# A change to a kernel

A Trainium2 kernel in Tile. Each change is traced through the code before it is run; then its result is given, and at the end why.

## The inputs

From the reference program:

~~~python
D_MODEL = 1024
BATCH = 1
SEQ = 256
DEPTH = 2
GRID_W = 64
CTX_LEN = 256
N_MIXERS = 2
N_ATTN_LAYERS = (DEPTH + N_MIXERS - 1) // N_MIXERS
N_LRU_LAYERS = DEPTH // N_MIXERS
HEAD_DIM = 64
N_HEADS = D_MODEL // HEAD_DIM
N_KV_HEADS = 4
GQA_GROUP = N_HEADS // N_KV_HEADS
WINDOW = 128
BLOCK = 128
ROPE_BASE = 10000.0
D_RNN = 1280
LRU_BLOCK_W = 256
N_LRU_BLOCKS = D_RNN // LRU_BLOCK_W
CONV_W = 4
CONV_LEFT = 2
LRU_C = 8.0
D_FF = 4 * D_MODEL
N_MOD = 6
EPS = 1e-6
NEG_INF = -1e30
DEPTH_2 = 1
N_Q_HEADS = 8
N_KV_HEADS_2 = 2
GQA_GROUP_2 = N_Q_HEADS // N_KV_HEADS_2
ATTN_W = N_Q_HEADS * HEAD_DIM
KV_W = N_KV_HEADS_2 * HEAD_DIM
Q_BLOCK = 128
ROPE_THETA = 10000.0
SSD_HEAD_DIM = 64
SSD_HEADS = 8
SSD_W = SSD_HEADS * SSD_HEAD_DIM
SSD_GROUPS = 2
HEADS_PER_GROUP = SSD_HEADS // SSD_GROUPS
D_STATE = 64
D_CONV = 7
CONV_CH = SSD_W + 2 * SSD_GROUPS * D_STATE
CHUNK = 128
SPLIT_SIZES = (ATTN_W, KV_W, KV_W, SSD_W, CONV_CH, 2 * SSD_HEADS, 2 * D_MODEL)
N_EXPERT_GROUPS = 4
def setup_inputs(seed=0):
    out = dict(first_inputs(seed))
    for name, value in second_inputs(seed + 1).items():
        if name != "x":
            out[name + "_2"] = value
    return out
def setup_inputs(seed=0):
    import zlib
    import numpy as np
    out = dict(_drawn_inputs(seed))
    spreads = {}
    factors = {'attn_sink': 8.0,
     'lru_conv_b': 2.769,
     'lru_b_a': 47.172,
     'lru_b_i': 23.423,
     'b_gate_2': 2.882,
     'q_norm_w_2': 8.0,
     'k_norm_w_2': 7.913,
     'conv_b_2': 3.245,
     'ssd_norm_w_2': 3.311,
     'b_router_group_2': 8.0,
     'b_router_expert_2': 20.876,
     'norm_ffn_w_2': 3.922}
    for name, (base, spread) in spreads.items():
        noise = np.random.default_rng([zlib.crc32(name.encode()), seed]).standard_normal(out[name].shape)
        drawn = base * np.exp(spread * noise) if base else spread * noise
        out[name] = __import__('jax').numpy.asarray(drawn.astype(out[name].dtype))
    for name, factor in factors.items():
        out[name] = (out[name] * factor).astype(out[name].dtype)
    return out
~~~

## The kernel

This version passes the check below. Parts that the changes do not touch are left out, as marked.

~~~python
import math
from collections import deque
from contextlib import ExitStack
import numpy as np
import concourse.bacc as _bacc
import concourse.bass as bass
import concourse.tile as _tile
from concourse import mybir
from concourse.bass_utils import run_bass_kernel_spmd as _run
F32 = mybir.dt.float32
F32R = mybir.dt.float32r
I32 = mybir.dt.int32
AF = mybir.ActivationFunctionType
OP = mybir.AluOpType
AX = mybir.AxisListType
PSUM = bass.MemoryType.PSUM
D = 1024
S = 256
KT = D // 128
EPS = 1e-6
HD = 64
GRID_W = 64
ACC, AUX = 4, 3
# ... lines 24 to 29 stand in the diff
    half = HD // 2
    row = np.repeat(np.arange(S // GRID_W, dtype=np.float32), GRID_W)
    col = np.tile(np.arange(GRID_W, dtype=np.float32), S // GRID_W)
    inv = (np.float32(10000.0) ** (-np.arange(0, half, 2, dtype=np.float32) / np.float32(half))).astype(np.float32)
    ar, ac = row[:, None] * inv[None, :], col[:, None] * inv[None, :]
    ang = np.concatenate([ar, ar, ac, ac], axis=-1)
    cos, sin = np.cos(ang).astype(np.float32), np.sin(ang).astype(np.float32)
    sign = np.where(np.arange(HD) % 32 < 16, -1.0, 1.0).astype(np.float32)
    return cos, sin * sign
def shape_constants():
    cos, sin = _rope_tables()
    r = np.arange(128)
    ident = np.eye(128, dtype=np.float32)
# ... lines 43 to 53 left out
    cst = np.concatenate([ident, slot, down, cosT, sinT, tok, m1, m0, upto, frm, behind, strict], axis=1)
    return {"cst": np.ascontiguousarray(cst, dtype=np.float32)}
CST = {"ident": (0, 128), "slot": (128, 192), "down": (192, 196)}
# ... lines 57 to 62 left out
VEC = {n: (sum(m for _, m in VECS[:i]), c) for i, (n, c) in enumerate(VECS)}
VEC_BLOCKS = -(-sum(m for _, m in VECS) // 128)
ROWS = (("attn_sink", 16), ("q_norm_w_2", 64), ("k_norm_w_2", 64), ("b_router_group_2", 4), ("b_router_expert_2", 16),
        ("dt_bias_2", 16), ("a_log_2", 16))
ROW = {n: (sum(m for _, m in ROWS[:i]), c) for i, (n, c) in enumerate(ROWS)}
ROW_N = sum(m for _, m in ROWS)
def lay_out(inputs):
    vecs = np.zeros((VEC_BLOCKS * 128, 128), np.float32)
    for n, (r, m) in VEC.items():
        v = np.asarray(inputs[n]).reshape(-1)
        if n == "d_skip_2":
            v = np.repeat(v, HD)
        vecs[r:r + m] = v.reshape(m, 128)
    rows = np.concatenate([np.asarray(inputs[n]).reshape(-1) for n, _ in ROWS])
    return {"vecs": vecs, "rows": rows}
LAID_OUT = {n for n, _ in VECS + ROWS}
class Raw:
    def __init__(self, tiles):
        self.tiles = tiles
    def __getitem__(self, key):
        _, k, *rest = key
        n = self.tiles[0].shape[1]
        i = (k.start if isinstance(k, slice) else k) // n
        k = slice(k.start - i * n, k.stop - i * n) if isinstance(k, slice) else k - i * n
        return self.tiles[i][(slice(None), k, *rest)]
class Stream:
    def __init__(self, k, split_ahead, raw_bufs, part_bufs):
        self.k, self.split_ahead = k, split_ahead
        self.raw_bufs, self.part_bufs = raw_bufs, part_bufs
# ... lines 92 to 104 stand in the diff
        t = self.k.wpool.tile([128, m, c], F32, name="wraw", tag="wraw", bufs=self.raw_bufs)
        for p, cols, ap in pieces:
            self.k.nc.sync.dma_start(t[p, :, cols] if len(pieces) > 1 else t, ap[:, k:k + m])
        tiles.append(t)
# ... lines 109 to 140 stand in the diff
        i = self.at
        assert self.plan[i][0] == name, (self.plan[i][0], name)
        split = self.plan[i][2]
# ... lines 144 to 150 stand in the diff
        return Raw(raw)
class K:
    def __init__(self, tc, es, ins):
        self.tc, self.nc, self.es, self.ins = tc, tc.nc, es, ins
# ... lines 155 to 161 stand in the diff
        self.slot = 0
        self.xs = {}
        self.pieces, self.loaded = self.expert_pieces(), deque()
        self.open = {}
        self.psum = self.opened("psum", space=PSUM)
        self.wpool = self.opened("weights", side="right")
# ... lines 168 to 171 left out
    def pool(self, name, **kw):
        return self.tc.tile_pool(name=name, bufs=1, reuse_waits="tile", **kw)
    def narrow(self):
        self.act = self.opened("act", side="right")
        self.x = self.act.tile([128, 2, D], F32, name="x")
# ... lines 177 to 182 stand in the diff
        return self.psum.tile(list(shape), F32, name=name, tag="aux", bufs=AUX)
    def consts(self):
        nc = self.nc
        self.vecs_all = self.cpool.tile([128, VEC_BLOCKS * 128], F32, name="vecs")
        self.vec = {n: self.vecs_all[:, r:r + m] for n, (r, m) in VEC.items()}
        self.c = {}
        c, c1 = self.constants(self.cpool, CST), self.constants(self.wide, CST_1)
        self.ident = self.c["ident"]
        self.row = self.cpool.tile([128, ROW_N], F32, name="rows")
        with self.pool("vstage") as pool:
# ... lines 193 to 195 left out
            for b in range(VEC_BLOCKS):
                ps = self.aux([128, 128], name="vT")
                nc.tensor.transpose(ps, stage[:, b], self.ident)
# ... lines 199 to 206 left out
    def constants(self, pool, where):
        a0, e0 = min(a for a, _ in where.values()), max(e for _, e in where.values())
# ... lines 209 to 219 left out
    def ada_setup(self):
# ... lines 221 to 228 left out
        for j in range(2):
            s = slice(j * KT, (j + 1) * KT)
# ... lines 231 to 233 left out
        self.coef = {l: self.cpool.tile([128, 4, KT, 2], F32, name=f"coef{l}") for l in range(2)}
        self.pick4 = self.cpool.tile([128, 4, 2], F32, name="pick4")
        nc.vector.tensor_copy(self.pick4, self.ident.rearrange("p (j t) -> p j t", j=4)[:, :, 0:2])
        self.pick = self.cpool.tile([128, 2], F32, name="pick")
        nc.vector.tensor_reduce(self.pick, self.ident.rearrange("p (j t) -> p t j", j=4)[:, :2], AX.X, OP.add)
    def ada_block_plan(self, k):
        self.ws.add(f"ada_b{k}", [(slice(None), slice(128 * i, 128 * i + 128),
                                    self.chunk("ada_w", 0, i * D + k * 128, 128)) for i in range(2)],
                    split=False, shape=[128, KT, 256])
    def ada_block(self, k):
        nc = self.nc
        w = self.ws.get(f"ada_b{k}")
        ps = self.psum.tile([128, 512], F32, name="ada_ps", tag="ada", bufs=1)[:, :256]
        for i in range(KT):
            j = i % 4
            nc.tensor.matmul(ps[32 * j:32 * j + 32], self.silu_c[:, i, :], w[:, i], start=i < 4, stop=i >= 4,
                             skip_group_check=True)
        return ps
    def ada_block_out(self, k, ps):
# ... lines 253 to 255 left out
        ps = self.aux([128, 2, 2], name="ada_t")
# ... lines 257 to 260 left out
        nc.vector.tensor_add(m, ps, bias.to_broadcast([128, 2, 2]))
        g = self.vec["norm_g"][:, k:k + 1]
        nc.vector.tensor_scalar(self.coef[0][:, 0, k], m[:, 1], 1.0, g, op0=OP.add, op1=OP.mult)
    def ada_plan(self, l, g, k):
        self.ws.add(f"ada{l}.{g}.{k}", self.ins["ada_w"][l, k * 128:(k + 1) * 128, g * 2048:(g + 1) * 2048]
                    .rearrange("p (j c) -> p j c", j=4), split=False)
    def ada_step(self, l, g, k):
        nc = self.nc
        w = self.ws.get(f"ada{l}.{g}.{k}")
        if k == 0:
            self.ada_ps = self.psum.tile([128, 512], F32, name="ada_ps", tag="ada", bufs=1)
        for j in range(4):
            nc.tensor.matmul(self.ada_ps[32 * j:32 * j + 32], self.silu_c[:, k], w[:, j],
                             start=k == 0, stop=k == KT - 1, skip_group_check=True)
        if k == KT - 1:
# ... lines 276 to 278 left out
            for b in range(4):
                nc.tensor.matmul(ps[:, b], sb[:, b * 128:(b + 1) * 128], self.pick4, start=True, stop=True,
                                 skip_group_check=True)
# ... lines 282 to 301 left out
    def rsqrt(self, v, n):
        y = self.small.tile([128, n], F32, name="rs_y")
        self.nc.gpsimd.tensor_tensor(y, v, self.mhalf[:, :n], op=OP.pow)
        return y
    def tmp(self, n=512, name="tmp"):
        return self.small.tile([128, n], F32, name=name, tag="tmp", bufs=TMP)
# ... lines 308 to 316 left out
        ps = self.aux([128, len(sums), nt], name="means")
# ... lines 318 to 322 left out
    def gate_rows(self, l, i):
        for t in range(self.G.shape[1]):
            for c in range(2):
                ps = self.aux()
                for k in range(4):
                    a = self.coef[l][:, i, 4 * c + k, t:t + 1].to_broadcast([128, 128])
                    self.nc.tensor.matmul(ps[:, k * 128:(k + 1) * 128], a, self.ident, start=True, stop=True,
                                          skip_group_check=True)
                self.nc.scalar.activation(self.G[:, t, c * 512:(c + 1) * 512], ps, AF.Copy)
    def y_done(self, t, i, c0, cols, y):
        nc = self.nc
        nc.scalar.activation(self.tmp(cols, "sq"), y, AF.Square, scale=D ** -0.5, accum_out=self.y_ms(t)[:, i:i + 1])
        nc.vector.tensor_mul(self.gy[:, t, c0:c0 + cols], y, self.G[:, t // 2, c0:c0 + cols])
    def y_ms(self, t):
        return self.sums[:, t, :3]
    def finish(self, t, n, out):
# ... lines 339 to 342 left out
        for c in range(2):
            d = slice(c * 512, (c + 1) * 512)
            nc.vector.scalar_tensor_tensor(out[:, d], gy[:, d], v, x[:, d], op0=OP.mult, op1=OP.add)
            nc.scalar.activation(self.tmp(512, "sq"), out[:, d], AF.Square, scale=D ** -0.5,
                                 accum_out=self.sums[:, t, 3 + c:4 + c])
        return self.inv_rms(self.sums[:, t, 3:5], 2)
    def inv_rms(self, ms, n):
        nc = self.nc
        v = self.small.tile([128, 1], F32, name="ms_eps", bufs=4)
        if n == 1:
            nc.vector.tensor_scalar(v, ms, EPS, None, op0=OP.add)
        else:
            nc.vector.tensor_scalar(v, ms[:, 0:1], ms[:, 1:2], EPS, op0=OP.add, op1=OP.add)
        if n == 3:
            nc.vector.tensor_add(v, v, ms[:, 2:3])
        y = self.small.tile([128, 1], F32, name="rms", bufs=6)
        nc.gpsimd.tensor_tensor(y, v, self.mhalf[:, :1], op=OP.pow)
        return y
    def pre(self, h, part, k, r, x, A, B):
        nc = self.nc
        a, e, i = part
        hi, lo = h
        if k % 2 == 0:
            self.xs[i] = []
            for t in range(a // 128, e // 128):
                xs = self.scratch.tile([128, 256], F32, name="xs", bufs=4)
                nc.vector.tensor_scalar(xs, x[:, t, k * 128:(k + 2) * 128], r[t], None, op0=OP.mult)
                self.xs[i].append(xs)
        ps = self.aux([128, e - a], name="hT")
        for j, xs in enumerate(self.xs[i]):
            nc.tensor.transpose(ps[:, j * 128:(j + 1) * 128], xs[:, k % 2 * 128:(k % 2 + 1) * 128], self.ident)
        if B is None:
            nc.scalar.activation(hi[:, k, a:e], ps, AF.Copy, scale=A(k, i))
            nc.vector.scalar_tensor_tensor(lo[:, k, a:e], ps, A(k, i), hi[:, k, a:e].bitcast(F32), op0=OP.mult,
                                           op1=OP.subtract)
        else:
            t = self.scratch.tile([128, e - a], F32, name="h_t", bufs=4)
            nc.scalar.activation(t, ps, AF.Identity, scale=A(k, i), bias=B(k, i))
            nc.scalar.activation(hi[:, k, a:e], t, AF.Copy)
            nc.vector.tensor_sub(lo[:, k, a:e], t, hi[:, k, a:e].bitcast(F32))
    def h_parts(self, n):
        pool = self.act if n == S else self.wide
        return [pool.tile([128, KT, n], F32R, name=f"h_{p}", tag=f"h_{p}") for p in ("hi", "lo")]
    def dense_set(self, ps, jobs, h, part, first, last):
        a, e, _ = part
        x = [lambda k, t=t: t[:, k, a:e] for t in h]
        for c in (0, 1):
            for k in range(KT // 2):
                for p, (w, c0) in list(zip(ps, jobs))[2 * c:2 * c + 2]:
                    self.dense(p[:, a:e], w, c0, x, (k,), first=first and k == 0, last=False)
        for k in range(KT // 2, KT - 2):
            for p, (w, c0) in zip(ps, jobs):
                self.dense(p[:, a:e], w, c0, x, (k,), first=False, last=False)
        for p, (w, c0) in zip(ps, jobs):
            self.dense(p[:, a:e], w, c0, x, range(KT - 2, KT), first=False, last=last)
# ... lines 398 to 400 left out
    def in_turn(self, n, end, names, A, B, out):
# ... lines 402 to 405 left out
        for t in range(n // 128):
            if t == 3:
                h = self.h_parts(n)
                for k in range(KT):
                    self.pre(h, parts[0], k, r, self.x if out is None else out, A, B)
            tail(t)
# ... lines 412 to 418 stand in the diff
        for part in parts:
# ... lines 420 to 425 stand in the diff
        nc = self.nc
        whi, wlo = w
        hi, lo = h
        s = slice(t * 128, (t + 1) * 128)
        kk = list(kk)
        for k in kk:
            a, b = hi(k0 + k)[:, s], lo(k0 + k)[:, s]
            nc.tensor.matmul(ps, a, whi[:, k], start=first and k == kk[0], stop=False, skip_group_check=True)
            nc.tensor.matmul(ps, a, wlo[:, k], start=False, stop=False, skip_group_check=True)
            nc.tensor.matmul(ps, b, whi[:, k], start=False, stop=last and k == kk[-1], skip_group_check=True)
    def dense(self, ps, w, c0, h, k_range=range(KT), k0=0, first=True, last=True):
        nc = self.nc
        whi, wlo = w
        hi, lo = h
        ks = list(k_range)
        for k in ks:
            a, b = whi[:, k0 + k, c0:c0 + 128], wlo[:, k0 + k, c0:c0 + 128]
            x, y = hi(k), lo(k)
            nc.tensor.matmul(ps, a, x, start=first and k == ks[0], stop=False, skip_group_check=True)
            nc.tensor.matmul(ps, a, y, start=False, stop=False, skip_group_check=True)
            nc.tensor.matmul(ps, b, x, start=False, stop=last and k == ks[-1], skip_group_check=True)
    def chunk(self, name, l, c0, cols, k0=0, kt=KT):
        w = self.ins[name]
        w = w[l] if l is not None else w
        return w[k0 * 128:(k0 + kt) * 128, c0:c0 + cols].rearrange("(k p) c -> p k c", p=128)
    def attn_steps(self):
# ... lines 452 to 455 left out
        for i in range(KT):
            for part in range(2):
# ... lines 458 to 460 left out
                pend.append((i, part))
# ... lines 462 to 466 left out
    def plan_attn(self, extra):
        extra = list(extra)
        for s in self.attn_steps():
            if s[0] == "v":
                self.ws.add("v", self.chunk("attn_w_qkv", 0, 1280, 256))
            elif s[0] == "q" and s[1] % 2 == 0 and s[1] > 0:
                self.ws.add(f"q{s[1]}", self.chunk("attn_w_qkv", 0, s[1] * 128, 256))
            elif s[0] == "f" and extra:
                self.ada_plan(*extra.pop(0))
        assert not extra
        self.plan_way_out(0, "wo", "attn_w_o", KT, self.HALVES)
    def rope(self, pool, dst, ps, scale=1.0):
# ... lines 479 to 484 left out
    def attention(self, pool, ohi, olo, early, hi, lo, gy, extra):
        nc, small = self.nc, self.small
        N = 2 * S
        extra = list(extra)
        h = (lambda k: hi[:, k], lambda k: lo[:, k])
# ... lines 490 to 496 left out
        def keys():
            for j, ps in enumerate(early[:2]):
                roped(kk[:, 0, 0, j], kk[:, 0, 1, j], ps, HD ** -0.5)
# ... lines 500 to 502 left out
        def roped(hi, lo, ps, scale=1.0):
            t = pool.tile([128, S], F32, name="roped", bufs=2)
            self.rope(pool, t, ps[:, :S], scale)
            nc.scalar.activation(hi[:, :S], t, AF.Copy)
            nc.vector.tensor_sub(lo[:, :S], t, hi[:, :S].bitcast(F32))
            nc.scalar.activation(hi[:, S:], ps[:, S:], AF.Copy, scale=scale)
            nc.vector.scalar_tensor_tensor(lo[:, S:], ps[:, S:], scale, hi[:, S:].bitcast(F32), op0=OP.mult,
                                           op1=OP.subtract)
        def values():
            whi, wlo = self.ws.get("v")
            for t in range(4):
                ps = self.acc(256)
                for k in range(KT):
                    a, b = hi[:, k, t * 128:(t + 1) * 128], lo[:, k, t * 128:(t + 1) * 128]
                    nc.tensor.matmul(ps, a, whi[:, k], start=k == 0, stop=False)
                    nc.tensor.matmul(ps, a, wlo[:, k], start=False, stop=False)
# ... lines 519 to 568 left out
        def output(i, part):
# ... lines 570 to 574 left out
            for p in range(2):
                pt = pool.tile([128, len(kts), S], F32, name="PT", bufs=2)
                for qt in range(2):
                    ps = self.aux([128, len(kts), 128], name="pT")
                    for kt in kts:
                        nc.tensor.transpose(ps[:, kt], P[qt, p][:, kt * 128:(kt + 1) * 128], self.ident)
                    nc.scalar.activation(pt[:, :, qt * 128:(qt + 1) * 128], ps, AF.Copy)
                PT[p] = pt
            po = self.aux([128, S], name="po")
            for kt in kts:
                for p in range(2):
                    nc.tensor.matmul(po[64 * p:64 * p + 64], v[:, v0 + kt, 64 * j:64 * j + 64], PT[p][:, kt],
                                     start=kt == 0, stop=kt == kts[-1], skip_group_check=True)
            c = slice(part * S, (part + 1) * S)
            nc.scalar.activation(ohi[:, i, c], po, AF.Copy)
            nc.vector.tensor_sub(olo[:, i, c], po, ohi[:, i, c].bitcast(F32))
        run = {"k": keys, "v": values, "q": q_tile, "s": scores, "o": output,
               "f": lambda: extra and self.ada_step(*extra.pop(0))}
        for step in self.attn_steps():
            run[step[0]](*step[1:])
    def way_out(self, l, name, kt, groups):
        c0 = 0
        for cols, rows in groups:
            k0 = 0
            for n in rows:
                yield f"{name}{c0}.{k0}", c0, cols, k0, n
                k0 += n
            assert k0 == kt
            c0 += cols
        assert c0 == D
    def plan_way_out(self, l, name, tensor, kt, groups):
        for key, c0, cols, k0, n in self.way_out(l, name, kt, groups):
            self.ws.add(key, self.chunk(tensor, l, c0, cols, k0=k0, kt=n))
    def project(self, l, name, h, n, kt, groups):
# ... lines 609 to 611 left out
        for g, (cols, rows) in enumerate(groups[:-1]):
            pss = [self.acc(cols) for _ in range(nt)]
            for _ in rows:
                key, c0, _, k0, kn = chunks[i]
                i += 1
                w = self.ws.get(key)
                for t, ps in enumerate(pss):
                    self.dense_t(ps, w, h, t, range(kn), k0, k0 == 0, k0 + kn == kt)
            for t, ps in enumerate(pss):
                self.y_done(t, g, c0, cols, ps)
        ws = [(self.ws.get(key), k0, kn) for key, _, _, k0, kn in chunks[i:]]
        c0, cols = chunks[i][1:3]
        def tail(t):
# ... lines 625 to 627 left out
            self.y_done(t, len(groups) - 1, c0, cols, ps)
        return tail, len(groups)
    HALVES = ((512, (4, 4)), (512, (4, 4)))
    def mlp_order(self):
        out = [("a", q, c) for q in (0,) for c in range(4)]
        for q in range(4):
            if q < 3:
                out.append(("a", q + 1, 0))
# ... lines 636 to 639 left out
    def plan_mlp(self, l, extra=()):
        extra = list(extra)
        order = self.mlp_order()
        for i, (kind, q, c) in enumerate(order):
            if kind == "a":
                self.ws.add(f"mlp{l}{kind}{q}{c}", self.chunk("mlp_w1", l, q * 1024 + c * 256, 256))
            else:
                self.ws.add(f"mlp{l}{kind}{q}{c}", self.chunk("mlp_w2", l, c // 2 * 512, 512, k0=q * 8 + c % 2 * 4, kt=4))
            if i > 1 and extra:
                self.ada_plan(*extra.pop(0))
    def mlp(self, pool, l, h, early, n, extra):
# ... lines 651 to 653 left out
        hi, lo = h
        h = (lambda k: hi[:, k], lambda k: lo[:, k])
# ... lines 656 to 658 left out
        extra = list(extra)
        def fill():
            if extra:
                self.ada_step(*extra.pop(0))
        def out_tile(q, c, t, ps):
# ... lines 664 to 678 stand in the diff
            if kind == "a":
                for u in range(2):
                    if i < 2:
                        ps = early[2 * i + u]
                    else:
# ... lines 684 to 687 left out
                    r = self.tmp(n, "relu")
# ... lines 689 to 692 left out
                    else:
                        if m % 4 == 0:
                            four = self.ahead.tile([128, 4, 2, n], F32R, name="hid", tag="shared", bufs=SHARED)
                        hh = four[:, m % 4]
                    nc.vector.tensor_mul(r, r, r)
                    nc.scalar.activation(hh[:, 0], r, AF.Copy)
                    nc.vector.tensor_sub(hh[:, 1], r, hh[:, 0].bitcast(F32))
                    hid[m] = hh
            else:
                if c % 2 == 0:
                    pss = [self.acc() for _ in range(nt)]
                for t, ps in enumerate(pss):
                    self.dense_t(ps, w, v, t, range(4), q * 8 + c % 2 * 4, c % 2 == 0, c % 2 == 1)
                    if t == nt // 2 - 1:
                        fill()
# ... lines 708 to 713 stand in the diff
            for c in range(2):
                self.dense_t(ps, ws[c], v, t, range(4), 24 + c * 4, c == 0, c == 1)
            out_tile(3, 1, t, ps)
        return tail, 2
    NB = 5
# ... lines 719 to 750 left out
    def lru_steps(self):
        for n in range(self.NB):
# ... lines 753 to 760 left out
            for w in {2: ("g0",), 3: ("g1", "g2"), 4: ("g3", "g4", "s0", "s1", "y4")}.get(n, ()):
# ... lines 762 to 764 left out
    def lru_gates(self, n, d):
        a, i = (self.ins[w][0, d, n].rearrange("(k p) c -> p k c", p=128) for w in ("lru_w_a", "lru_w_i"))
        return [(slice(None), slice(0, 256), a), (slice(None), slice(256, 512), i)]
    def plan_lru(self):
        for s in self.lru_steps():
            if s[0] in ("scan", "y"):
                continue
            if s[0] == "ai":
                self.ws.add(f"ai{s[1]}{s[2]}", self.lru_gates(s[1], s[2]), split=False, shape=[128, 2, 512])
            else:
                c = s[1] * 256 + (1280 if s[0] == "rec" else 0)
                self.ws.add(f"{s[0]}{s[1]}", self.chunk("lru_w_in", 0, c, 256))
        self.plan_way_out(0, "lo", "lru_w_out", 10, self.LRU_OUT)
    LRU_OUT = ((512, (4, 4, 2)), (256, (5, 5)), (256, (5, 5)))
    def lru(self, pool, early, hi, lo, yhi, ylo, REC):
        nc = self.nc
        N = 2 * S
        h = (lambda k: hi[:, k], lambda k: lo[:, k])
        hx = (lambda k: hi[:, k, :S], lambda k: lo[:, k, :S])
        cw, cb = self.vec["lru_conv_w"], self.vec["lru_conv_b"]
        U, V, batch = {}, {}, {}
        def rec(n):
            if n > 1:
                w = self.ws.get(f"rec{n}")
# ... lines 789 to 804 left out
        def ai(n, d):
            w = self.ws.get(f"ai{n}{d}")
# ... lines 807 to 809 left out
            for j in range(2):
# ... lines 811 to 825 left out
                units.append((m, d, t, q, i))
# ... lines 827 to 840 left out
        def gate(n):
            w = self.ws.get(f"gate{n}")
# ... lines 843 to 851 left out
        def y(n):
            for m in (2 * n, 2 * n + 1):
                q = V[m]
                nc.vector.scalar_tensor_tensor(q, q, 0.5, REC[m], op0=OP.mult, op1=OP.mult)
                nc.scalar.activation(yhi(m), q, AF.Copy)
# ... lines 857 to 860 left out
    def layer1(self, h, early):
        hi, lo = h
        xc = self.x
        with self.pool("lru") as pool:
# ... lines 865 to 869 left out
            def ylo(m):
                return parts[:, 10 + m] if m < 6 else lo[:, m - 6, S:]
            self.lru(pool, early, hi, lo, yhi, ylo, REC)
        self.narrow()
        x, self.x = self.x, xc
        with self.pool("gate") as pool:
            self.G = pool.tile([128, 1, D], F32, name="G")
            self.gate_rows(1, 1)
            end = self.project(0, "lo", (yhi, ylo), S, 10, self.LRU_OUT)
            h, early = self.transition(S, end, self.mlp_names(1), self.factor(1, 2), self.shift(1, 1), x)
        self.close("wide")
        self.ahead = self.opened("we")
# ... lines 882 to 889 left out
    def mix_setup(self):
# ... lines 891 to 905 left out
        self.rt = self.cpool.tile([128, 2, 2, 2, HD], F32, name="rt")
        cos = c["cos_t"].rearrange("p (t d) -> p t d", t=2)
        sin = c["sin_t"].rearrange("p (t d) -> p t d", t=2)
        for j in range(2):
            w = self.get_row(("q_norm_w_2", "k_norm_w_2")[j])
            if j == 0:
                nc.vector.tensor_scalar(w, w, HD ** -0.5, None, op0=OP.mult)
            nc.vector.tensor_mul(self.rt[:, :, j, 0], cos, w[:, None, :].to_broadcast([128, 2, HD]))
            ws = w.rearrange("p (a b c) -> p a b c", a=2, b=2)
            for t in range(2):
                o = self.rt[:, t, j, 1].rearrange("p (a b c) -> p a b c", a=2, b=2)
                sn = sin[:, t].rearrange("p (a b c) -> p a b c", a=2, b=2)
# ... lines 918 to 929 stand in the diff
            self.ws.add(f"ao{c}", [(slice(64 * j, 64 * j + 64), slice(None), w[j][:, :, c:c + 512]) for j in range(2)],
                        shape=[128, 4, 512])
        for c in range(0, D, 512):
            self.ws.add(f"so{c}", self.chunk("w_ssd_o_2", 0, c, 512, kt=4))
        self.plan_way_out(0, "out", "w_out_2", KT, self.HALVES)
    def scaled(self, x, b, A, n, hi, lo):
        nc = self.nc
        for k in range(hi.shape[1]):
            t = self.tmp(n, "h_t")
            nc.vector.scalar_tensor_tensor(t, x(k), A(k), b[:, :n], op0=OP.mult, op1=OP.mult)
            nc.scalar.activation(hi[:, k], t, AF.Copy)
            nc.vector.tensor_sub(lo[:, k], t, hi[:, k].bitcast(F32))
        return hi, lo
    def mix(self, pool, early, hi, lo):
# ... lines 944 to 949 stand in the diff
        qk_t, qkr_t, two = (shared(n).rearrange("p a b -> p (a b)") for n in ("qk", "qkr", "two"))
        probs = two[:, :1024].rearrange("p (b q k) -> p b q k", b=2, q=2)
        mats = two[:, 1024:].rearrange("p (b c q) -> p b c q", b=2, c=2)
        v = qk_t[:, 1280:1536].rearrange("p (t c) -> p t c", t=2)
# ... lines 954 to 960 left out
        aT, zu, xbc = shared("aT", F32R), shared("zu"), shared("xbc")
# ... lines 962 to 965 left out
        def xbc_tile(m, ps):
# ... lines 967 to 970 left out
            nc.scalar.activation(z, ps, AF.Copy)
            nc.scalar.activation(u, ps, AF.Identity, scale=self.cwh[:, 18 + m:19 + m], bias=self.cwh[:, 42 + m:43 + m])
            U[m] = z, u
        def conv(m):
            z, u = U.pop(m)
# ... lines 976 to 978 left out
                nc.vector.scalar_tensor_tensor(u[:, a:e], z[:, a + d:e + d], self.cwh[:, tap * 6 + m:tap * 6 + m + 1],
                                               u[:, a:e], op0=OP.mult, op1=OP.add)
            th = t_tile()
            nc.scalar.activation(th, u, AF.Tanh)
# ... lines 983 to 1002 stand in the diff
        qkT = qk_t[:, :1280].rearrange("p (i s) -> p i s", i=5)
# ... lines 1004 to 1010 stand in the diff
                    a, b = hi[:, k, t * 128:(t + 1) * 128], lo[:, k, t * 128:(t + 1) * 128]
                    nc.tensor.matmul(ps, a, whi[:, k], start=k == 0, stop=False)
                    nc.tensor.matmul(ps, a, wlo[:, k], start=False, stop=False)
                    nc.tensor.matmul(ps, b, whi[:, k], start=False, stop=k == KT - 1)
                n = 256 if c < 2 else 128
                nc.scalar.activation(qk_t[:, t, c * 256:c * 256 + n], ps[:, :n], AF.Copy)
                if c == 2:
                    nc.scalar.activation(v[:, t], ps[:, n:], AF.Copy)
        def z_tiles(m0):
            w = self.ws.get(f"in{768 + m0 * 128}")
            for m, c in ((m0, 0), (m0 + 1, 128)):
                ps = self.acc(S)
                self.dense(ps, w, c, h)
                t = t_tile()
                nc.scalar.activation(t, ps, AF.Tanh, scale=0.5)
                nc.vector.scalar_tensor_tensor(zg[:, m], t, 1.0, ps, op0=OP.add, op1=OP.mult)
        qkv_cols(0)
        qkv_cols(1)
        dtr = pool.tile([128, 2, 16], F32, name="dt_raw")
        nc.vector.tensor_add(dtr, pd, self.get_row("dt_bias_2")[:, None, :].to_broadcast([128, 2, 16]))
        dt = self.softplus(dtr.rearrange("p t r -> p (t r)"), 32, pool).rearrange("p (t r) -> p t r", t=2)
        da = pool.tile([128, 2, 16], F32, name="dt_a")
        nc.vector.tensor_mul(da, dt, self.a[:, None, :].to_broadcast([128, 2, 16]))
        upto = [self.c["upto"], self.c["from"]]
        pc = self.aux([128, 48], name="cum_ps")
        for d in range(2):
            nc.tensor.matmul(pc[:, 16 * d:16 * d + 16], upto[d], da[:, :, 8 * d:8 * d + 8], start=True, stop=True,
                             skip_group_check=True)
            nc.tensor.matmul(pc[:, 32 + 8 * d:40 + 8 * d], self.c["behind" if d == 0 else "strict"],
                             da[:, d, 8 * d:8 * d + 8], start=True, stop=True, skip_group_check=True)
        ncum = pool.tile([128, 2, 2, 8], F32, name="ncum")
        nc.vector.tensor_scalar(ncum.rearrange("p d c h -> p (d c h)"), pc[:, :32], -1.0, None, op0=OP.mult)
        rest = pool.tile([128, 2, 8], F32, name="rest")
        nc.vector.tensor_copy(rest.rearrange("p d h -> p (d h)"), pc[:, 32:48])
        qkv_cols(2)
        z_tiles(0)
        z_tiles(2)
        qk = qk_t.rearrange("p t (h d) -> p t h d", d=HD)
        ms = small.tile([128, 2, 10], F32, name="qk_ms", bufs=1)
        for t in range(2):
            nc.scalar.activation(rot, qk_t[:, t], AF.Square)
            nc.vector.tensor_reduce(ms[:, t], rot.rearrange("p (h d) -> p h d", d=HD), AX.X, OP.add)
        ms = ms.rearrange("p t h -> p (t h)")
        nc.vector.tensor_scalar(ms, ms, 1.0 / HD, EPS, op0=OP.mult, op1=OP.add)
        rs = self.rsqrt(ms, 20).rearrange("p (t h) -> p t h", t=2)
        qkr = qkr_t[:, :1280].rearrange("p (t i c) -> p t i c", t=2, i=5)
        for t in range(2):
            x = qk[:, t]
            nc.vector.tensor_mul(x, x, rs[:, t, :, None].to_broadcast([128, 10, HD]))
            r = rot.rearrange("p (h d) -> p h d", d=HD)
            for j, h0, nh in ((0, 0, 8), (1, 8, 2)):
                xs = x[:, h0:h0 + nh].rearrange("p h (a b c) -> p h a b c", a=2, b=2)
                rr = r[:, h0:h0 + nh].rearrange("p h (a b c) -> p h a b c", a=2, b=2)
                sn = self.rt[:, t, j, 1].rearrange("p (a b c) -> p a b c", a=2, b=2)
                for a in range(2):
                    for b in range(2):
                        nc.vector.tensor_mul(rr[:, :, a, b], xs[:, :, a, 1 - b],
                                             sn[:, None, a, b].to_broadcast([128, nh, 16]))
                xh = x[:, h0:h0 + nh]
                nc.vector.tensor_mul(xh, xh, self.rt[:, t, j, 0][:, None, :].to_broadcast([128, nh, HD]))
# ... lines 1071 to 1074 left out
        for i in range(5):
            ps = self.aux([128, S], name="qkT_ps")
            for t in range(2):
                nc.tensor.transpose(ps[:, t * 128:(t + 1) * 128], qkr[:, t, i], ident)
            nc.scalar.activation(qkT[:, i], ps, AF.Copy)
        bc = qkr_t[:, 1024:].rearrange("p (g j s) -> p g j s", g=2, j=2)
        pt = qkr_t[:, :1024].rearrange("p (j k s) -> p j k s", j=2, k=2)
        for g in range(2):
            ps = self.aux([128, 2, S], name="bc_ps")
            for j in range(2):
                nc.tensor.matmul(ps[:, j], xbc[64 * g:64 * g + 64, 4, j * 128:(j + 1) * 128],
                                 xbc[64 * g:64 * g + 64, 5, :], start=True, stop=True, skip_group_check=True)
            nc.scalar.activation(bc[:, g], ps, AF.Copy)
        def attn(i):
            pss = [self.aux([128, 2, S], name="sc2") for _ in range(2)]
            for qt in range(2):
                for p in range(2):
                    nc.tensor.matmul(pss[p][:, qt], qkT[64 * p:64 * p + 64, i, qt * 128:(qt + 1) * 128],
                                     qkT[64 * p:64 * p + 64, 4, :], start=True, stop=True, skip_group_check=True)
            for p in range(2):
                ps = pss[p]
                mx, sm = (small.tile([128, 2], F32, name=f"{n}2", bufs=4) for n in ("mx", "sm"))
                nc.vector.tensor_reduce(mx, ps, AX.X, OP.max, negate=True)
# ... lines 1098 to 1101 left out
                pp = self.aux([128, 2, 2, 128], name="pT2")
                for qt in range(2):
                    nc.vector.tensor_scalar(e[:, qt], e[:, qt], sm[:, qt:qt + 1], None, op0=OP.mult)
                    for kt in range(2):
                        nc.tensor.transpose(pp[:, kt, qt], e[:, qt, kt * 128:(kt + 1) * 128], ident)
                nc.scalar.activation(pt[:, p], pp.rearrange("p k q c -> p k (q c)"), AF.Copy)
            po = self.psum.tile([128, 512], F32, name="po2", tag="ada", bufs=1)[:, :S]
            for kt in range(2):
                for p in range(2):
                    nc.tensor.matmul(po[64 * p:64 * p + 64], v[:, kt, 64 * p:64 * p + 64], pt[:, p, kt],
                                     start=kt == 0, stop=kt == 1, skip_group_check=True)
            nc.scalar.activation(aT[0][:, i], po, AF.Copy)
            nc.vector.tensor_sub(aT[1][:, i], po, aT[0][:, i].bitcast(F32))
        def ssd(i):
            ps = self.aux([128, 2, 128], name="xs_ps")
            for t in range(2):
                nc.tensor.transpose(ps[:, t], xbc[:, i, t * 128:(t + 1) * 128], ident)
            nc.scalar.activation(x_t, ps, AF.Copy)
            M = []
            for p in range(2):
# ... lines 1122 to 1125 left out
                pb = self.aux([128, 2, 2, 128], name="cum_b")
                for d in range(2):
                    for c in range(2):
                        nc.tensor.matmul(pb[:, d, c], da[:, c, d * 8 + hd:d * 8 + hd + 1].to_broadcast([128, 128]),
                                         upto[d], start=True, stop=True, skip_group_check=True)
                e = pool.tile([128, 2, 2, 128], F32, name="dec", bufs=2)
                mask = self.c["m10"].rearrange("p (d q) -> p d q", d=2)
                nc.vector.tensor_add(e, pb, mask[:, :, None, :].to_broadcast([128, 2, 2, 128]))
                for d in range(2):
# ... lines 1135 to 1142 left out
                    q = slice((1 - d) * 128, (2 - d) * 128)
# ... lines 1144 to 1148 left out
                M.append(m)
            py = self.psum.tile([128, 512], F32, name="py", tag="ada", bufs=1)[:, :S]
            for j in range(2):
                for p in range(2):
                    nc.tensor.matmul(py[64 * p:64 * p + 64], x_t[:, j, p * 64:p * 64 + 64], M[p][:, j],
                                     start=j == 0, stop=j == 1, skip_group_check=True)
# ... lines 1155 to 1184 left out
        ms = small.tile([128, 2], F32, name="ssd_ms", bufs=1)
# ... lines 1186 to 1189 left out
        for _ in range(6):
# ... lines 1191 to 1217 left out
        def out_tile(t, c, ps):
            d = slice(c * 512, (c + 1) * 512)
            pieces = 2 if t == c == 1 else 1
            n = 4 // pieces
            xt = self.tmp(512, "xT").rearrange("p (k c) -> p k c", k=4)
            for i in range(pieces):
                at = slice(c * 512 + i * n * 128, c * 512 + (i + 1) * n * 128)
# ... lines 1225 to 1251 left out
    def route(self, r):
        nc = self.nc
        def t(name, *shape):
            return self.small.tile([128, *shape], F32, name=name, bufs=1)
# ... lines 1256 to 1360 left out
    def experts(self, pool, p, out, comb, rank, first):
# ... lines 1362 to 1365 left out
        ident = self.ident
# ... lines 1367 to 1385 left out
        for e in range(NP):
# ... lines 1387 to 1389 left out
            for name in ("w1_2", "w3_2"):
                ps = self.aux() if hs else self.psum.tile([128, 512], F32, name="h", tag="ada", bufs=1)
                for k0 in range(0, KT, 2):
                    ws = [weights(name, i, k0, 0) for i in ids]
                    for k in range(2):
                        for u in range(q):
                            nc.tensor.matmul(ps[u * CAP:(u + 1) * CAP], hg[:, k0 + k, u * CAP:(u + 1) * CAP],
                                             ws[u][:, k], start=k0 + k == 0, stop=k0 + k == KT - 1,
                                             skip_group_check=True)
# ... lines 1399 to 1443 left out
    def load_piece(self):
# ... lines 1445 to 1447 left out
        name, e, k0, c0 = piece
# ... lines 1449 to 1466 left out
        got, w = self.loaded.popleft()
# ... lines 1468 to 1617 left out
~~~

## The check

Each version is built for the chip and then run in the instruction-level simulator with its race detector on. The run must end, and the outputs must be finite and agree with the reference within bounds. A version can fail by a data race, a semaphore race, a deadlock, NaN or inf, wrong values, a read of memory that it has not written, or a refusal by the build. The simulator fills memory that was never written with NaN and refuses most reads of bytes that still belong to an earlier tile. Tile gives a tile its slot at its first write; tiles of one tag take their slots in the order in which the code first writes them, while other ready work may be reordered; a deadlock over slots is found when the kernel is built.

## Change 1, to the kernel above

~~~diff
--- before.py
+++ after.py
@@ -24,6 +24,9 @@
 AHEAD, SHARED, WE = 8, 6, 4
 WHOLE = ("shared", "whi", "wlo", "x")
 TMP = 3
+PREP = (18, 21, 23)
+MIX_FIRST = (1280, 1536, 0)
+PAUSE = True
 RAW = 6
 Q0 = 1
 def _rope_tables():
@@ -92,13 +95,14 @@
         self.plan, self.raw, self.parts = [], {}, {}
         self.at = self.loaded = self.cut = self.split_out = 0
         self.held = 0
-    def add(self, name, ap, split=True, shape=None, place=None):
+        self.paused = False
+    def add(self, name, ap, split=True, shape=None):
         if shape is None:
             shape, ap = list(ap.shape), [(slice(None), slice(None), ap)]
         n, c = shape[1:]
-        self.plan.append((name, ap, split, shape, n if n * c <= 1024 else -(-n // 2), place))
+        self.plan.append((name, ap, split, shape, n if n * c <= 1024 else -(-n // 2)))
     def _load(self):
-        name, pieces, split, (_, n, c), m, _ = self.plan[self.loaded]
+        name, pieces, split, (_, n, c), m = self.plan[self.loaded]
         tiles = self.raw.setdefault(self.loaded, [])
         k = len(tiles) * m
         m = min(m, n - k)
@@ -109,32 +113,25 @@
         self.held += 1
         self.loaded += k + m >= n
     def _cut(self):
-        name, pieces, split, shape, m, place = self.plan[self.cut]
+        name, pieces, split, shape, m = self.plan[self.cut]
         if split:
             nc = self.k.nc
-            if place:
-                hi, lo = (Raw(place()) for _ in range(2))
-            else:
-                hi, lo = (Raw([self.k.wpool.tile(shape, F32R, name=tag, tag=tag, bufs=self.part_bufs)])
-                          for tag in ("whi", "wlo"))
-                self.split_out += 1
+            hi = self.k.wpool.tile(shape, F32R, name="whi", tag="whi", bufs=self.part_bufs)
+            lo = self.k.wpool.tile(shape, F32R, name="wlo", tag="wlo", bufs=self.part_bufs)
             n = max(shape[1] // 4, 1) if shape[1] * shape[2] > 512 else m
-            for a in range(0, shape[1], n):
-                raw = self.raw[self.cut][a // m][:, a % m:a % m + n]
-                x, y = hi[:, a:a + n], lo[:, a:a + n]
-                nc.scalar.activation(x, raw, AF.Copy)
-                nc.vector.tensor_sub(y, raw, x.bitcast(F32))
+            self.k.cut(Raw(self.raw[self.cut]), hi, lo, range(0, shape[1], n), n)
             self.parts[self.cut] = (hi, lo)
             self.held -= len(self.raw.pop(self.cut))
+            self.split_out += 1
         self.cut += 1
     def ahead_to(self, i):
-        n = self.split_ahead + self.plan[i][2]
+        n = self.split_ahead * (not self.paused) + self.plan[i][2]
         while True:
             while self.loaded < len(self.plan) and self.held < self.raw_bufs:
                 self._load()
             while self.cut < self.loaded and not self.plan[self.cut][2]:
                 self.cut += 1
-            if self.cut >= self.loaded or self.split_out >= n and not self.plan[self.cut][5]:
+            if self.cut >= self.loaded or self.split_out >= n:
                 return
             self._cut()
     def get(self, name):
@@ -144,7 +141,7 @@
         self.ahead_to(i)
         self.at += 1
         if split:
-            self.split_out -= not self.plan[i][5]
+            self.split_out -= 1
             return self.parts.pop(i)
         raw = self.raw.pop(i)
         self.held -= len(raw)
@@ -155,7 +152,7 @@
         self.cpool = es.enter_context(tc.tile_pool(name="consts", bufs=1))
         self.small = es.enter_context(tc.tile_pool(name="small", bufs=2))
         self.ws = Stream(self, 1, RAW, 2)
-        self.coef = {}
+        self.coef, self.ready = {}, {}
         self.wide = self.we_pool = None
         self.ring = (["ahead"] * AHEAD + ["shared", "rest"] * (SHARED - 1) + ["wraw"] * RAW + ["whi", "rest"] * 2 +
                      ["wlo", "rest"] * 2 + ["x", "rest"] + ["we"] * WE)
@@ -177,6 +174,17 @@
         self.gy = self.act.tile([128, 2, D], F32, name="gy", tag="gy")
     def close(self, name):
         self.open.pop(name).close()
+    def cut(self, raw, hi, lo, at, n):
+        for a in at:
+            x, y = hi[:, a:a + n], lo[:, a:a + n]
+            self.nc.scalar.activation(x, raw[:, a:a + n], AF.Copy)
+            self.nc.vector.tensor_sub(y, raw[:, a:a + n], x.bitcast(F32))
+    def prepare(self, name, ap, raw, hi, lo, n=2):
+        self.nc.sync.dma_start(raw, ap)
+        self.cut(raw, hi, lo, range(0, KT, n), n)
+        self.ready[name] = hi, lo
+    def first_chunks(self, names):
+        return [self.ready.pop(name, None) or self.ws.get(name) for name in names]
     def acc(self, n=512, name="acc"):
         return self.psum.tile([128, n], F32, name=name, tag="acc", bufs=ACC)
     def aux(self, shape=(128, 512), name="aux"):
@@ -412,7 +420,7 @@
             r[t] = self.finish(t, ny, out)
         if out is not None:
             self.x = out
-        ws = [self.ws.get(name) for name in names]
+        ws = self.first_chunks(names)
         h = h or self.h_parts(n)
         jobs = [(ws[j // 2], (j % 2) * 128) for j in range(4)]
         ps = [self.acc(n) for _ in jobs]
@@ -420,6 +428,9 @@
             if part[0] or n == S:
                 for k in range(KT):
                     self.pre(h, part, k, r, self.x, A, B)
+            if self.ws.paused:
+                self.ws.paused = False
+                self.ws.ahead_to(self.ws.at - 1)
             self.dense_set(ps, jobs, h, part, part is parts[0], part is parts[-1])
         return h, ps
     def dense_t(self, ps, w, h, t, kk, k0=0, first=True, last=True):
@@ -664,15 +675,24 @@
             y = gy[:, t, c * 512:(c + 1) * 512]
             if q == 0:
                 nc.scalar.activation(y, ps, AF.Copy)
+            elif q < 3:
+                nc.vector.tensor_add(y, ps, y)
             else:
-                nc.vector.tensor_add(y, ps, y)
-            if q == 3:
-                self.y_done(t, c, c * 512, 512, y)
+                z = self.tmp(512, "y")
+                nc.vector.tensor_add(z, ps, y)
+                self.y_done(t, c, c * 512, 512, z)
         for i, (kind, q, c) in enumerate(order[:-2]):
             if i > 1:
                 w = self.ws.get(f"mlp{l}{kind}{q}{c}")
             if l == 0 and i == 6:
                 self.mix_setup()
+            if l == 1 and i in PREP:
+                c0 = MIX_FIRST[PREP.index(i)]
+                n, tag, bufs = (2, "ahead", AHEAD) if i != PREP[2] else (1, "shared", SHARED)
+                self.prepare(f"in{c0}", self.chunk("w_in_2", 0, c0, 256),
+                             self.ahead.tile([128, KT, 256], F32, name="in", tag="shared", bufs=SHARED),
+                             *(Raw([self.ahead.tile([128, KT // n, 256], F32R, name="in", tag=tag, bufs=bufs)
+                                    for _ in range(n)]) for _ in range(2)))
             if i == 8:
                 self.G = pool.tile([128, n // S, D], F32, name="G")
                 self.gate_rows(l, 3)
@@ -708,6 +728,7 @@
                 if c % 2:
                     for t, ps in enumerate(pss):
                         out_tile(q, c // 2, t, ps)
+        self.ws.paused = PAUSE and l == 1
         ws = [self.ws.get(f"mlp{l}b3{c}") for c in (2, 3)]
         def tail(t):
             ps = self.acc()
@@ -918,12 +939,8 @@
                 for b in range(2):
                     nc.vector.tensor_mul(o[:, :, b], sn[:, :, b], ws[:, :, 1 - b])
     def plan_mix(self):
-        def place():
-            return [self.ahead.tile([128, 4, 256], F32R, name="in", tag="ahead", bufs=AHEAD) for _ in range(2)]
-        for c in (1280, 1536, 1792):
-            self.ws.add(f"in{c}", self.chunk("w_in_2", 0, c, 256), place=place if c < 1792 else None)
-        self.ws.add("in2048", self.chunk("w_in_2", 0, 2048, 16))
-        for c in (0, 256, 512, 768, 1024, *range(2064, 4112, 256)):
+        self.ws.add("in1792", self.chunk("w_in_2", 0, 1792, 256))
+        for c in (256, 512, 768, 1024, *range(2064, 4112, 256)):
             self.ws.add(f"in{c}", self.chunk("w_in_2", 0, c, 256))
         w = self.ins["w_attn_o_2"][0].rearrange("(j i d) c -> j d i c", j=2, i=4)
         for c in range(0, D, 512):
@@ -944,6 +961,8 @@
         nc, small = self.nc, self.small
         h = (lambda k: hi[:, k], lambda k: lo[:, k])
         ident = self.ident
+        self.prepare("dt", self.chunk("w_in_2", 0, 2048, 16), *(pool.tile([128, KT, 16], d, name=f"dtw_{i}")
+                                                                for i, d in enumerate((F32, F32R, F32R))), KT)
         nc.scalar.dma_start(self.constants(pool, CST_2), self.ins["cst"][:, 964:])
         def shared(name, dtype=F32):
             return self.ahead.tile([128, 8, S], dtype, name=name, tag="shared", bufs=SHARED)
@@ -983,20 +1002,22 @@
             nc.vector.scalar_tensor_tensor(xbc[:, m], th, 1.0, u, op0=OP.add, op1=OP.mult)
         for m in range(4):
             xbc_tile(m, early[m])
-        w = self.ws.get("in1792")
+        w, = self.first_chunks(["in1792"])
         for m in (4, 5):
             ps = self.acc(S)
             self.dense(ps, w, (m % 2) * 128, h)
             xbc_tile(m, ps)
-        whi, wlo = self.ws.get("in2048")
-        pd = self.aux([128, 2, 16], name="dt_ps")
+        whi, wlo = self.ready.pop("dt")
+        ps = self.aux([16, S], name="dt_ps")
+        for k in range(KT):
+            nc.tensor.matmul(ps, whi[:, k], hi[:, k], start=k == 0, stop=False)
+            nc.tensor.matmul(ps, wlo[:, k], hi[:, k], start=False, stop=False)
+            nc.tensor.matmul(ps, whi[:, k], lo[:, k], start=False, stop=k == KT - 1)
+        dtT = self.tmp(S, "dtT")[:16]
+        nc.scalar.activation(dtT, ps, AF.Copy)
+        pd = self.aux([128, 2, 16], name="dt_t")
         for t in range(2):
-            s = slice(t * 128, (t + 1) * 128)
-            for k in range(KT):
-                nc.tensor.matmul(pd[:, t], hi[:, k, s], whi[:, k], start=k == t == 0, stop=False, skip_group_check=True)
-                nc.tensor.matmul(pd[:, t], hi[:, k, s], wlo[:, k], start=False, stop=False, skip_group_check=True)
-                nc.tensor.matmul(pd[:, t], lo[:, k, s], whi[:, k], start=False, stop=k == KT - 1,
-                                 skip_group_check=True)
+            nc.tensor.transpose(pd[:, t], dtT[:, t * 128:(t + 1) * 128], ident[:16, :16])
         conv(4)
         conv(5)
         rot = two[:, 1024:1664]
@@ -1004,7 +1025,7 @@
         x_t = qk_t[:, 1536:1792].rearrange("p (t c) -> p t c", t=2)
         qk_t = qk_t[:, :1280].rearrange("p (t c) -> p t c", t=2)
         def qkv_cols(c):
-            whi, wlo = self.ws.get(f"in{c * 256}")
+            (whi, wlo), = self.first_chunks([f"in{c * 256}"])
             for t in range(2):
                 ps = self.acc(256)
                 for k in range(KT):
~~~

### Trace

1. The diff, hunk by hunk.
 - Constants: `PREP`, `MIX_FIRST` and `PAUSE` are added.
 - Stream: `place` goes, `paused` arrives, and the cutting loop moves to `K.cut`; tags `whi`/`wlo`, 2 slots each.
 - K: adds `ready`, `cut`, `prepare`, `first_chunks`.
 - `in_turn`: takes weights by `first_chunks` and lifts the pause before `dense_set`.
 - `mlp`: at q=3 the sum goes to a `tmp` tile `z`. At i = 18, 21, 23 of layer 1, three chunks are prepared in tags `shared` (6) and `ahead` (8). The pause is set at the end.
 - `plan_mix`: drops in1280, in1536, in2048 and in0.
 - `mix`: dt weights go into three pool tiles. The dt product becomes [16, 256] in an aux bank, is copied to `dtT`, and is transposed twice into `pd`.

2. `K.cut` through `Raw`. For a stream chunk [128,8,256], m=4 and n=2, so a = 0,2,4,6. `Raw(...)[:, 4:6]` has n=4, i=1 and gives tile 1, slice 0:2. The old code gave `raw[a // m][:, a % m:a % m + n]`, the same bytes. For a prepared chunk, `hi` is two tiles of [128,4,256], and a=6 gives tile 1, slice 2:4. For in0, `KT // n` is 8 with one tile. Later `whi[:, k]` and `whi[:, k0 + k, c0:c0 + 128]` reach `Raw` with an integer k, which it handles. Indices agree.

3. Stream order. After the pause lifts, gets by printed lines run in1792, then `qkv_cols(0)` from `ready`, in256, in512, then `z_tiles` in768 and in1024. The plan holds in1792, 256, 512, 768, 1024, then 2064 on: same order, so the assert in `get` holds. The transition's names are not printed, but the old plan began with in1280 and in1536 and asserted its order, so these two are what it takes, and both are in `ready`. `first_chunks` pops a tuple, which is true, so `ws.get` is not called for them.

4. Can the pause leave a get without its parts? Before it, a split get leaves `split_out` = 1, with the next chunk cut. With the pause, n = 0 + 1. `get(b3 2)` finds 1 >= 1 and returns; the chunk is already cut; `split_out` is 0. `get(b3 3)` cuts one and takes it. In `in_turn`, `ahead_to(self.ws.at - 1)` has n = 2 and cuts in1792 and in256. These need both `whi` slots, held by b3 2 and b3 3, whose last readers are the tails; every `tail(t)` is called earlier in the code. Then `get("in1792")` finds 2 >= 2. No circular wait arises here.

5. The `shared` slots in `mlp`. Each `four` covers two "a" steps and is read until the quarter's last "b" steps. Lines 636 to 639 are left out; four lines after `("a", q + 1, 0)` fit the four b steps followed by the next a steps. On that order i=16 is b(1,3), 18 is a(2,2), 20 is a(3,0), 22 is b(2,1), 23 is b(2,2), 24 is b(2,3).
 - At 18: the first four of q=2 (1), plus the raw tile: 2 of 6.
 - At 21: q=2 (2), q=3 (1), raw: 4.
 - At 23: q=2 (2), q=3 (1), raw, hi, lo: exactly 6.
 - At 26 the second four of q=3 needs a slot; the raw tile of in0 was last read by the cut at 23, earlier in the code.
 The free pool hands out whichever slot is released, so the count fits. Had a(3,2) preceded i=23 the count would be 7; that rests on the hidden lines.

6. The `ahead` slots. Four tiles at 18 and four at 21 make 8 = `AHEAD`, the same number the old `place` took. Each is [128,4,256], 4 KiB per partition, the shape of before. They are read in `dense_set`.

7. Does in0, held in two `shared` slots until `qkv_cols(0)`, starve `mix`? Six shared tiles are named: qk, qkr, two, aT, zu, xbc. Slots are given at first write. Before or within `qkv_cols(0)` the printed writes are xbc (by `conv`) and qk_t; zu may be written by the hidden lines. `two` as `rot`, `qkr` and `aT` are written later in the printed lines. That is 3 plus 2; even with `two` early it is 6. The hidden helper `t_tile` cannot be checked; the printed lines show no seventh.

8. The q=3 sum. `z` is written from PSUM and gy; VectorE has one PSUM input there, as allowed. `y_done` squares `z` and writes `gy = z * G`. `z` and `sq` hold two of three `tmp` slots. Tile orders the gy read and the later gy write. Values are unchanged.

9. The dt weights. `prepare("dt", ..., KT)` gets raw, hi, lo as F32, F32R, F32R, each [128,8,16], 512 bytes. The names `dtw_0..2` differ, so they get separate slots. Growth is 1.5 KiB; the total cannot be formed. The cut is one step, 0:8, after the DMA by a tracked dependency.

10. The dt product. lhsT `whi[:, k]` is [128,16] and rhs `hi[:, k]` is [128,256], so the output is [16,256], 1 KiB of one bank. Three products per k match the old hi·hi, hi·lo, lo·hi terms. `start` is set once at k=0 and the last matmul has stop at k=7. The Trainium skill says the first matmul clears the bank's bits over the written quadrant; partitions 16 to 31 get bits but are never read. ScalarE copies rows 0:16 to `dtT`, and only those are read, so unwritten rows of the tmp slot do not matter.

11. The transposes. in [16,128], identity [16,16], out `pd[:, t]` [128,16], all fp32. The second transpose's clear touches bits, not the first's data. `pd[:, t, r]` is token by column, as `dtr` expects. aux holds `ps` and `pd` of 3 slots; `ps` frees after the copy.

12. DMA queue. The prepared raw loads go on `nc.sync` among stream loads. `_load` runs only while `held < raw_bufs`, so every stream load's slot was released by earlier code, and the prepared loads find free `shared` slots (step 5). The queue does not block on later work.

13. Weighing: no certain fault appears. The riskiest new access is the set of `shared` tiles at i=23, full at 6 of 6; `self.cut(raw, hi, lo, ...)` releasing the raw tile before a(3,2) closes it, on the inferred order. A slot deadlock there or in `mix` is the main residual risk. The forecast is that the version passes.

Verdict before the run: it passes the check (chance of passing: 80 in 100).

### Result

The version was refused by the build.

~~~text
AssertionError: matmul output free dimension mismatch: expected 256 (rhs free dimension), but got 2
  line 1617, in run: h, early = self.layer1(*self.layer0(r))
  line 904, in layer1: end = self.mlp(pool, 1, h, early, S, ())
  line 705, in mlp: self.dense(ps, w, u * 128, h)
  line 455, in dense: nc.tensor.matmul(ps, a, x, start=first and k == ks[0], stop=False, skip_group_check=True)
~~~

## Trying a fix

The message says that in `dense`, called from `mlp`, the rhs `x` has 256 columns, but the output `ps` has 2. The 256 is the token count: `mlp` receives `S` as its parameter `n`, and `hi[:, k]` is that wide. The 2 comes from the change's line `n, tag, bufs = (2, "ahead", AHEAD) ...`, which rebinds the parameter at i = 18, the first entry of `PREP`. The next accumulator of an "a" step is then likely `self.acc(n)` in a left-out line, hence 2 columns wide. `self.tmp(n, "relu")` and the `four` tile would shrink too. The repair must leave `n` alone, so the number of tiles per part gets its own name in all three uses. Restoring `n` afterwards would leave the misuse in place. The `n` of `prepare`, `cut` and `qkv_cols` is their own.

~~~diff
--- before.py
+++ after.py
@@ -689,9 +689,9 @@
             if l == 1 and i in PREP:
                 c0 = MIX_FIRST[PREP.index(i)]
-                n, tag, bufs = (2, "ahead", AHEAD) if i != PREP[2] else (1, "shared", SHARED)
+                pieces, tag, bufs = (2, "ahead", AHEAD) if i != PREP[2] else (1, "shared", SHARED)
                 self.prepare(f"in{c0}", self.chunk("w_in_2", 0, c0, 256),
                              self.ahead.tile([128, KT, 256], F32, name="in", tag="shared", bufs=SHARED),
-                             *(Raw([self.ahead.tile([128, KT // n, 256], F32R, name="in", tag=tag, bufs=bufs)
-                                    for _ in range(n)]) for _ in range(2)))
+                             *(Raw([self.ahead.tile([128, KT // pieces, 256], F32R, name="in", tag=tag, bufs=bufs)
+                                    for _ in range(pieces)]) for _ in range(2)))
             if i == 8:
                 self.G = pool.tile([128, n // S, D], F32, name="G")
~~~

With `n` left at 256, accumulators, `relu` tiles and `four` keep their widths, and the prepared chunks keep two tiles of [128,4,256] or one of [128,8,256]. The patch adds no tile. The first refusal came before slots were settled, so a second fault may show: `shared` stands at 6 of 6 at i = 23 on an inferred order, and the three dt tiles add 1.5 KiB to a total that cannot be formed. A pass is still likelier. Chance of passing: 77 in 100.

The patched version passed the check.

The pass confirms that the rebound `n` was the fault and that nothing later hid behind it; the patched version was not run on a chip. That the output is allocated by `self.acc(n)` was a guess at a left-out line. The rename cures the fault for the check, adds no order and gives up no part of the change. The pass bears out the slot counts only in that no deadlock was found.

## Why change 1 failed

Outside DoubleRow mode, a matmul output must have the free size of its right operand; for this matmul the message says so. In Python, an assignment inside `mlp` to a parameter's name changes every later use of it in the function, on later trips of the loop too. Before the change, no printed line of `mlp` assigned `n`, so the width passed by the caller held to the end.

On a chip. The build refuses this version, so no program exists and nothing reaches a chip.

The trace in hindsight. No step compared the new `n` with the parameter. Step 5 followed slots through the trips after i = 18 but did not reread `n` there. Its slot counts do not depend on the width, but on its inferred order the later `four` tiles `[128, 4, 2, n]` would have a last dimension of 2 at i = 18 and i = 20, and 1 at i = 26.

Step 2 even evaluated `KT // n` as 8 for in0, and steps 2 and 6 gave the other tiles as [128,4,256], which needs n = 2; neither asked where that `n` was stored. Step 1 listed the prepared chunks at 18, 21 and 23 and left out the assignment.

The signature `def mlp(self, pool, l, h, early, n, extra)` and the later `self.tmp(n, "relu")` are printed in the kernel; reading them against the new assignment would have shown the clash before the run. Step 13's "no certain fault appears" is therefore false. The slot deadlock that it feared did not show in the patched version, which passed.

To carry over. When a change adds an assignment inside a long function, check each assigned name against the function's parameters and its later uses, including later trips of the same loop. Here a split count took the name of the token width.
